# A change to a kernel

A Trainium2 kernel in Tile. Each change is traced through the code before it is run; then its result is given, and at the end why.

## The inputs

From the reference program:

~~~python
D_MODEL = 1024
BATCH = 1
SEQ = 256
DEPTH = 2
D_MIX = D_MODEL
D_POOL = D_MIX // 2
D_HGRN = D_MIX - D_POOL
POOL_WINDOWS = (2, 4, 8, 16)
N_POOL_GROUPS = len(POOL_WINDOWS)
POOL_GROUP_DIM = D_POOL // N_POOL_GROUPS
HGRN_HEADS = 4
HGRN_HEAD_DIM = D_HGRN // HGRN_HEADS
CHUNK = 64
D_IN = D_POOL + 4 * D_HGRN
D_FF = ((8 * D_MODEL // 3 + 127) // 128) * 128
ALPHA = (2.0 * DEPTH) ** 0.25
BETA = (8.0 * DEPTH) ** -0.25
LN_EPS = 1e-5
RMS_EPS = 1e-6
kernel_name = "macaron_pool_hgrn2_deepnorm_hybrid"
_drawn_inputs = setup_inputs
def setup_inputs(seed: int = 0) -> dict:
    key = jax.random.key(seed)
    ks = jax.random.split(key, 16)
    nrm = jax.random.normal
    f32 = jnp.float32
    x = nrm(ks[0], (BATCH, SEQ, D_MODEL), f32)
    w_in = nrm(ks[1], (DEPTH, D_MODEL, D_IN), f32) * D_MODEL ** -0.5
    pool_w = nrm(ks[2], (DEPTH, N_POOL_GROUPS, POOL_GROUP_DIM, POOL_GROUP_DIM), f32) * POOL_GROUP_DIM ** -0.5
    pool_scale = 1.0 + 0.02 * nrm(ks[3], (DEPTH, D_POOL), f32)
    lb_param = 0.5 * nrm(ks[4], (DEPTH, D_HGRN), f32)
    hgrn_norm_g = 1.0 + 0.02 * nrm(ks[5], (DEPTH, HGRN_HEAD_DIM), f32)
    w_out = nrm(ks[6], (DEPTH, D_MIX, D_MODEL), f32) * (D_MIX ** -0.5 * BETA)
    ffn1_gate = nrm(ks[7], (DEPTH, D_MODEL, D_FF), f32) * D_MODEL ** -0.5
    ffn1_up = nrm(ks[8], (DEPTH, D_MODEL, D_FF), f32) * D_MODEL ** -0.5
    ffn1_down = nrm(ks[9], (DEPTH, D_FF, D_MODEL), f32) * (D_FF ** -0.5 * BETA)
    ffn2_gate = nrm(ks[10], (DEPTH, D_MODEL, D_FF), f32) * D_MODEL ** -0.5
    ffn2_up = nrm(ks[11], (DEPTH, D_MODEL, D_FF), f32) * D_MODEL ** -0.5
    ffn2_down = nrm(ks[12], (DEPTH, D_FF, D_MODEL), f32) * (D_FF ** -0.5 * BETA)
    ln_g = 1.0 + 0.02 * nrm(ks[13], (DEPTH, 3, D_MODEL), f32)
    ln_b = 0.02 * nrm(ks[14], (DEPTH, 3, D_MODEL), f32)
    return {"x": x, "w_in": w_in, "pool_w": pool_w, "pool_scale": pool_scale, "lb_param": lb_param,
            "hgrn_norm_g": hgrn_norm_g, "w_out": w_out, "ffn1_gate": ffn1_gate, "ffn1_up": ffn1_up,
            "ffn1_down": ffn1_down, "ffn2_gate": ffn2_gate, "ffn2_up": ffn2_up, "ffn2_down": ffn2_down,
            "ln_g": ln_g, "ln_b": ln_b}
def setup_inputs(seed=0):
    import zlib
    import numpy as np
    out = dict(_drawn_inputs(seed))
    spreads = {}
    factors = {'pool_scale': 8.0, 'hgrn_norm_g': 8.0}
    for name, (base, spread) in spreads.items():
        noise = np.random.default_rng([zlib.crc32(name.encode()), seed]).standard_normal(out[name].shape)
        drawn = base * np.exp(spread * noise) if base else spread * noise
        out[name] = __import__('jax').numpy.asarray(drawn.astype(out[name].dtype))
    for name, factor in factors.items():
        out[name] = (out[name] * factor).astype(out[name].dtype)
    return out
~~~

## The kernel

This version passes the check below.

~~~python
from contextlib import ExitStack
import numpy as np
import concourse.bass as bass
import concourse.tile as tile
from concourse import mybir
from concourse.masks import make_identity
from concourse._compat import with_exitstack
F32 = mybir.dt.float32
F32R = mybir.dt.float32r
U8 = mybir.dt.uint8
AF = mybir.ActivationFunctionType
ALU = mybir.AluOpType
PSUM = bass.MemoryType.PSUM
P = 128
D = 1024
S = 256
DEPTH = 2
KT = D // P
DFF = 2816
GW = 256
NG = DFF // GW
NB = 5
NH = 4
ET = 1024
ALPHA = (2.0 * DEPTH) ** 0.25
LN_EPS = 1e-5
RMS_EPS = 1e-6
LEVELS = (128, 64, 32, 16, 8, 4, 2)
WINDOWS = (2, 4, 8, 16)
WOUT_ORDER = (4, 5, 6, 7, 0, 1, 2, 3)
TINY = 2.0 ** -60
NEG = -1e30
RAW, NW, NX, ND = 5, 8, 2, 5
AHEAD = 400
class Later:
    def __init__(self):
        self.clock, self.count, self.queue = 0, 0, []
    def __call__(self, slots, fn):
        self.queue.append((self.clock + slots, self.count, fn))
        self.count += 1
    def run(self, until):
        while self.queue:
            item = min(self.queue, key=lambda q: q[:2])
            if item[0] > until:
                return
            self.queue.remove(item)
            item[2]()
    def tick(self):
        self.clock += 1
        self.run(self.clock)
    def wait(self, ready):
        while not ready():
            item = min(self.queue, key=lambda q: q[:2])
            self.queue.remove(item)
            item[2]()
@with_exitstack
def trunk(ctx: ExitStack, tc: tile.TileContext, t, out: bass.AP):
    nc = tc.nc
    pool = lambda name, bufs, **kw: ctx.enter_context(tc.tile_pool(name=name, bufs=bufs, **kw))
    cp = pool("const", 1)
    rawp = pool("raw", RAW)
    wp = pool("w", NW)
    xp = pool("x", 3)
    xtp = pool("xt", 3)
    sp = pool("small", 2)
    gbp = pool("gb", 1)
    psa = pool("psa", 4, space=PSUM)
    psg = pool("psg", 2, space=PSUM)
    pst = pool("pst", 2, space=PSUM)
    ctx.enter_context(tc.manual_schedule(engines={mybir.EngineType.PE}))
    later = Later()
    def scoped(name):
        p = tc.tile_pool(name=name, bufs=1, side="right", reuse_waits="tile")
        return p, p.__enter__()
    def mm3(ps, lh, ll, wh, wl, start, stop):
        nc.tensor.matmul(ps, lh, wh, start=start, stop=False)
        nc.tensor.matmul(ps, lh, wl, start=False, stop=False)
        nc.tensor.matmul(ps, ll, wh, start=False, stop=stop)
        later.tick()
    def halves(dst_h, dst_l, src):
        nc.scalar.copy(dst_h, src)
        nc.vector.tensor_tensor(dst_l, src, dst_h.bitcast(F32), ALU.subtract)
    def weight(src, p=None, name="w", bufs=NW, cuts=1):
        p = p or wp
        raw = rawp.tile([P, ET], F32, name="raw")
        wh = p.tile([P, ET], F32R, name=name + "h", bufs=bufs)
        wl = p.tile([P, ET], F32R, name=name + "l", bufs=bufs)
        for c in range(cuts):
            cs = slice(c * ET // cuts, (c + 1) * ET // cuts)
            nc.sync.dma_start(raw[:, cs], src[:, cs])
            halves(wh[:, cs], wl[:, cs], raw[:, cs])
        return wh, wl
    x, xT = [None, None], [None, None]
    class Transposed:
        def __init__(self, nat, slots):
            self.h = xtp.tile([P, KT, P], F32R, name="xth")
            self.l = xtp.tile([P, KT, P], F32R, name="xtl")
            self.nat, self.done = nat, 0
            for n in slots:
                later(n, self.part)
        def part(self):
            c = self.done
            pt = pst.tile([P, 4, P], F32, name="pt")
            for k in range(4):
                nc.tensor.transpose(pt[:, k, :], self.nat[:, (4 * c + k) * P:(4 * c + k + 1) * P], ident)
            halves(self.h[:, 4 * c:4 * c + 4, :], self.l[:, 4 * c:4 * c + 4, :], pt)
            self.done = c + 1
    def project(hf, ps, ws):
        xt = xT[hf]
        for kt in range(KT):
            later.wait(lambda: xt.done > kt // 4)
            wh, wl = ws[kt // 2]
            cs = slice((kt % 2) * 512, (kt % 2) * 512 + 512)
            mm3(ps, xt.h[:, kt, :], xt.l[:, kt, :], wh[:, cs], wl[:, cs], kt == 0, kt == KT - 1)
    def load_x(hf):
        x[hf] = xp.tile([P, D], F32, name="x")
        for c in range(2):
            cs = slice(c * 512, c * 512 + 512)
            nc.sync.dma_start(x[hf][:, cs], t["x"][hf * P:(hf + 1) * P, cs])
    load_x(0)
    ident = cp.tile([P, P], F32, name="ident")
    make_identity(nc, ident)
    neghalf = cp.tile([P, NH], F32, name="neghalf")
    nc.gpsimd.memset(neghalf, -0.5)
    cumM = cp.tile([P, 9, P], F32R, name="cumM")
    masks = cp.tile([P, 896], U8, name="masks")
    dmask = cp.tile([P, 512], U8, name="dmask")
    bands = cp.tile([P, 3, 4, P], F32, name="bands")
    pscale = cp.tile([P, DEPTH, 4], F32, name="pscale")
    la = cp.tile([P, 512], F32, name="la")
    lm = cp.tile([P, 512], F32, name="lm")
    def load_consts():
        for j in range(2):
            n = 4 + j
            cm = rawp.tile([P, n, P], F32, name="raw", padded_shape=[P, 5, P])
            nc.sync.dma_start(cm, t["cumM"][:, 4 * j:4 * j + n, :])
            nc.scalar.copy(cumM[:, 4 * j:4 * j + n, :], cm)
        for dst, src, n in ((masks, t["masks"], 896), (dmask, t["dmask"], 512)):
            st = rawp.tile([P, n], F32, name="raw")
            nc.sync.dma_start(st, src)
            nc.vector.tensor_copy(dst, st)
        nc.sync.dma_start(bands, t["bands"])
        nc.sync.dma_start(pscale, t["pscale"])
    def load_gb(l, i):
        g = gbp.tile([P, D], F32, name="lng")
        b = gbp.tile([P, D], F32, name="lnb")
        nc.sync.dma_start(g, t["ln_g"][l, i:i + 1, :].to_broadcast([P, D]))
        nc.sync.dma_start(b, t["ln_b"][l, i:i + 1, :].to_broadcast([P, D]))
        return g, b
    def layer_norm(hf, accs, scale, gb, last=False):
        z = xp.tile([P, D], F32, name="x")
        st = sp.tile([P, 2, 6], F32, name="st")
        mv = sp.tile([P, 2], F32, name="mv")
        rs = sp.tile([P, 1], F32, name="rs")
        for c in range(2):
            cs = slice(c * 512, c * 512 + 512)
            nc.vector.scalar_tensor_tensor(z[:, cs], accs[c], scale, x[hf][:, cs], ALU.mult, ALU.add)
            nc.vector.bn_stats(st[:, c, :], z[:, cs])
        nc.vector.bn_aggr(mv, st.rearrange("p a b -> p (a b)"))
        nc.vector.tensor_scalar_add(rs, mv[:, 1:2], LN_EPS / ALPHA ** 2)
        nc.gpsimd.tensor_tensor(rs, rs, neghalf[:, 0:1], ALU.pow)
        for c in range(2):
            cs = slice(c * 512, c * 512 + 512)
            nc.vector.scalar_tensor_tensor(z[:, cs], z[:, cs], mv[:, 0:1], gb[0][:, cs], ALU.subtract, ALU.mult)
            nc.vector.scalar_tensor_tensor(z[:, cs], z[:, cs], rs, gb[1][:, cs], ALU.mult, ALU.add)
            if last:
                nc.sync.dma_start(out[hf * P:(hf + 1) * P, cs], z[:, cs])
        x[hf] = z
        if not last:
            xT[hf] = Transposed(z, (13, 14))
    class FFN:
        def __init__(self, l, w, ln_i, last, held=None):
            self.gu_src, self.dn_src, self.last = t["gu"][l, w], t["dn"][l, w], last
            self.held = held or scoped("ffn")
            self.p = self.held[1]
            self.accs = [None, None]
            self.gw, self.dw, self.ht = {}, {}, {}
            self.ln = (l, ln_i)
            self.gb = None
            self.n = 0
        def weights(self, g, cuts=1):
            ws = []
            for kq in range(4):
                extra = self.n % (NW + NX) >= NW
                ws.append(weight(self.gu_src[g, kq], *((self.p, "wx", NX) if extra else (wp, "w", NW)), cuts))
                self.n += 1
            self.gw[g] = ws
        def G(self, g, hf):
            if g not in self.gw:
                self.weights(g)
            ps = psg.tile([P, 2 * GW], F32, name="gu")
            project(hf, ps, self.gw[g])
            if g not in self.dw:
                self.dw[g] = [weight(self.dn_src[2 * g + i], self.p, "d", ND) for i in range(2)]
            sil = self.p.tile([P, GW], F32, name="sil", bufs=2)
            hn = self.p.tile([P, GW], F32, name="hn", bufs=2)
            with tc.high_priority(offset=AHEAD):
                nc.scalar.activation(sil, ps[:, 0:GW], AF.Silu)
                nc.vector.tensor_tensor(hn, sil, ps[:, GW:2 * GW], ALU.mult)
            later(2 if g == NG - 1 and hf == 1 else 6, lambda: self.T(g, hf, hn))
        def T(self, g, hf, hn):
            pt = pst.tile([P, 2, P], F32, name="pt")
            for i in range(2):
                nc.tensor.transpose(pt[:, i, :], hn[:, i * P:(i + 1) * P], ident)
            hth = self.p.tile([P, 2, P], F32R, name="hth", bufs=2)
            htl = self.p.tile([P, 2, P], F32R, name="htl", bufs=2)
            with tc.high_priority(offset=AHEAD):
                halves(hth, htl, pt)
            self.ht[g, hf] = (hth, htl)
        def D(self, g, hf):
            later.wait(lambda: (g, hf) in self.ht)
            hth, htl = self.ht[g, hf]
            if g == 0:
                self.accs[hf] = [psa.tile([P, 512], F32, name="acc") for _ in range(2)]
            if self.gb is None:
                self.gb = load_gb(*self.ln)
            dw = self.dw[g]
            for c in range(2):
                cs = slice(c * 512, c * 512 + 512)
                for i in range(2):
                    mm3(self.accs[hf][c], hth[:, i, :], htl[:, i, :], dw[i][0][:, cs], dw[i][1][:, cs],
                        g == 0 and i == 0, g == NG - 1 and i == 1)
            if g == NG - 1:
                layer_norm(hf, self.accs[hf], 0.5 / ALPHA, self.gb, self.last)
        def run(self):
            G, D = self.G, self.D
            G(0, 0)
            G(1, 0)
            D(0, 0)
            G(0, 1)
            D(1, 0)
            for s in range(2, NG):
                G(s, 0)
                D(s - 2, 1)
                G(s - 1, 1)
                D(s, 0)
            G(NG - 1, 1)
            D(NG - 2, 1)
            D(NG - 1, 1)
    def lower_bounds():
        pr = rawp.tile([P, 2, 512], F32, name="raw")
        for i in range(2):
            nc.sync.dma_start(pr[:, i, :], t["lb"][i:i + 1, :].to_broadcast([P, 512]))
        p0, p1 = pr[:, 0, :], pr[:, 1, :]
        m, r = la, lm
        nc.vector.tensor_tensor(m, p0, p1, ALU.max)
        for p in (p0, p1):
            nc.vector.tensor_tensor(p, p, m, ALU.subtract)
            nc.scalar.activation(p, p, AF.Exp)
        nc.vector.tensor_tensor(m, p0, p1, ALU.add)
        nc.vector.reciprocal(r, m)
        for p in (p0, p1):
            nc.vector.tensor_tensor(p, p, r, ALU.mult)
        nc.vector.tensor_tensor(p1, p0, p1, ALU.add)
        nc.vector.tensor_tensor(p1, p1, p0, ALU.subtract)
        nc.vector.tensor_scalar(p0, p1, -1.0, 1.0, ALU.mult, ALU.add)
        for dst, v in ((m, p1), (r, p0)):
            nc.vector.tensor_scalar_max(dst, v, TINY)
            nc.scalar.activation(dst, dst, AF.Ln)
            nc.vector.tensor_scalar(v, v, 0.0, NEG, ALU.is_le, ALU.mult)
            nc.vector.tensor_tensor(dst, dst, v, ALU.add)
    def log_sigmoid(dst, src, tmp):
        nc.scalar.activation(tmp, src, AF.Abs)
        nc.scalar.activation(tmp, tmp, AF.Exp, scale=-1.0)
        nc.scalar.activation(tmp, tmp, AF.Ln, bias=1.0)
        nc.vector.scalar_tensor_tensor(dst, src, 0.0, tmp, ALU.min, ALU.subtract)
    def mixer(l, before):
        win = t["win"][l]
        W = {}
        def block(b, hf):
            if b not in W:
                W[b] = [weight(win[b, kq]) for kq in range(4)]
            ps = psg.tile([P, 512], F32, name="gu")
            project(hf, ps, W[b])
            return ps
        before.held[0].__exit__(None, None, None)
        guard, mp = scoped("mix")
        ps_f0 = block(0, 0)
        tc.keep_in_program_order(nc.scalar.preload_act_table_set("natural_log_exp_and_others"))
        if l == 0:
            load_consts()
        pw = mp.tile([P, 4, P], F32, name="pw")
        nc.sync.dma_start(pw, t["pw"][l])
        gn = mp.tile([P, P], F32, name="gn")
        nc.sync.dma_start(gn, t["gn"][l:l + 1, :].to_broadcast([P, P]))
        lf, kn, qn, v, sg, u, mt = ([None, None] for _ in range(7))
        kT, qT, A256, Pm, P01 = [None, None], [None, None], [None, None], [None, None], [None]
        def mixed(hf):
            mt[hf] = (xtp.tile([P, KT, P], F32R, name="xth"), xtp.tile([P, KT, P], F32R, name="xtl"))
            return mt[hf]
        def post_f(hf, ps):
            f = mp.tile([P, 512], F32, name="tA", bufs=2)
            nc.scalar.copy(f, ps)
            tmp = mp.tile([P, 512], F32, name="tB", bufs=2)
            ls = mp.tile([P, 512], F32, name="tC", bufs=2)
            log_sigmoid(ls, f, tmp)
            if l > 0:
                nc.vector.tensor_tensor(ls, ls, lm, ALU.add)
            kn[hf] = mp.tile([P, 512], F32, name="kn")
            nc.vector.tensor_tensor(f, ls, f, ALU.subtract)
            nc.scalar.activation(kn[hf], f, AF.Exp)
            if l > 0:
                nc.vector.tensor_tensor(tmp, ls, la, ALU.subtract)
                nc.vector.tensor_tensor(ls, ls, la, ALU.max)
                nc.scalar.activation(tmp, tmp, AF.Abs)
                nc.scalar.activation(tmp, tmp, AF.Exp, scale=-1.0)
                nc.scalar.activation(tmp, tmp, AF.Ln, bias=1.0)
                nc.vector.tensor_tensor(ls, ls, tmp, ALU.add)
            lh = mp.tile([P, 512], F32R, name="lh", bufs=2)
            ll = mp.tile([P, 512], F32R, name="ll", bufs=2)
            halves(lh, ll, ls)
            lf[hf] = (lh, ll)
            def go():
                kT[hf] = flip(kn[hf], "kT")
            later(13, go)
        def flip(nat, name):
            pt = pst.tile([P, NH, P], F32, name="pt")
            for h in range(NH):
                nc.tensor.transpose(pt[:, h, :], nat[:, h * P:(h + 1) * P], ident)
            o = mp.tile([P, NH, P], F32, name=name)
            nc.vector.tensor_copy(o, pt)
            return o
        def post_q(hf, ps):
            A256[hf] = mp.tile([P, NH, P], F32, name=f"A{hf}")
            q = mp.tile([P, 512], F32, name="tA", bufs=2)
            nc.scalar.activation(q, ps, AF.Copy, scale=float(P) ** -0.5)
            def go():
                qT[hf] = flip(q, "qT")
                later(4, lambda: diagonal(hf))
                for h in range(NH):
                    later(2 + 2 * h, lambda h=h: decays(hf, h))
                later(10, lambda: grams(hf, 0))
                later(15, lambda: grams(hf, 1))
                if hf == 1:
                    later(20, cross)
            later(3, go)
        def diagonal(hf):
            Pm[hf] = mp.tile([P, NH, P], F32, name="Pm", bufs=2)
            nc.gpsimd.memset(Pm[hf], 0.0)
            pd = psa.tile([P, NH, P], F32, name="acc")
            for h in range(NH):
                nc.tensor.matmul(pd[:, h, :], kT[hf][:, h, :], qT[hf][:, h, :], start=True, stop=True)
            nc.vector.copy_predicated(Pm[hf], dmask.rearrange("p (h t) -> p h t", h=NH), pd)
        Es = [[None, None], [None, None]]
        def order(hf):
            return ([0, 1, 2, 3, 5, 6, 7], 4) if hf == 0 else ([0, 1, 2, 3, 4, 5, 6], 7)
        def decays(hf, h):
            lh, ll = lf[hf]
            hp, j = h // 2, h % 2
            if j == 0:
                Es[hf][hp] = mp.tile([P, 2, 8, P], F32, name="E", bufs=2)
            E = Es[hf][hp]
            hs = slice(h * P, (h + 1) * P)
            for c in range(2):
                pe = psa.tile([P, 4, P], F32, name="acc")
                m0 = 4 * c + c * hf
                nc.tensor.matmul(pe, lh[:, hs], cumM[:, m0:m0 + 4, :], start=True, stop=False)
                nc.tensor.matmul(pe, ll[:, hs], cumM[:, m0:m0 + 4, :], start=False, stop=True)
                nc.scalar.activation(E[:, j, 4 * c:4 * c + 4, :], pe, AF.Exp)
            if j == 0:
                return
            pairs = slice(2 * hp, 2 * hp + 2)
            idx, x256 = order(hf)
            for i in range(7):
                B = LEVELS[i]
                half = B // 2
                view = lambda a: a.rearrange("p j (n b) -> p j n b", b=B)
                e = view(E[:, :, idx[i], :])
                for src, sl in ((kT, slice(0, half)), (qT, slice(half, B))):
                    s_ = view(src[hf][:, pairs, :])
                    nc.vector.tensor_tensor(e[:, :, :, sl], e[:, :, :, sl], s_[:, :, :, sl], ALU.mult)
            nc.vector.tensor_tensor(A256[hf][:, pairs, :], E[:, :, x256, :],
                                    (kT if hf == 0 else qT)[hf][:, pairs, :], ALU.mult)
        def grams(hf, hp):
            E = Es[hf][hp]
            pairs = slice(2 * hp, 2 * hp + 2)
            idx, x256 = order(hf)
            for n in range(0, 7, 4):
                ps = psa.tile([P, 4, 2, 64], F32, name="acc")
                levels = range(n, min(n + 4, 7))
                view = lambda a, B: a.rearrange("p j (n b) -> p j n b", b=B)
                for i in levels:
                    B = LEVELS[i]
                    e = view(E[:, :, idx[i], :], B)
                    for j in range(2):
                        nc.tensor.matmul(ps[:, i - n, j, :], E[:, j, idx[i], :], e[:, j, :, B // 2:B],
                                         start=True, stop=True)
                for i in levels:
                    B = LEVELS[i]
                    nc.vector.copy_predicated(
                        view(Pm[hf][:, pairs, :], B)[:, :, :, B // 2:B],
                        masks[:, i * P:(i + 1) * P].rearrange("p (j n b) -> p j n b", j=2, b=B // 2),
                        ps[:, i - n].rearrange("p j (n b) -> p j n b", b=B // 2))
        def cross():
            px = psa.tile([P, NH, P], F32, name="acc")
            for h in range(NH):
                nc.tensor.matmul(px[:, h, :], A256[0][:, h, :], A256[1][:, h, :], start=True, stop=True)
            P01[0] = mp.tile([P, NH, P], F32, name="P01")
            nc.scalar.copy(P01[0], px)
        def post_v(hf, ps):
            v[hf] = mp.tile([P, 512], F32, name="v", bufs=2)
            nc.scalar.copy(v[hf], ps)
        def post_g(hf, ps):
            g = mp.tile([P, 512], F32, name="tA", bufs=2)
            nc.scalar.copy(g, ps)
            tmp = mp.tile([P, 512], F32, name="tB", bufs=2)
            s_ = mp.tile([P, 512], F32, name="sg", bufs=2)
            log_sigmoid(s_, g, tmp)
            nc.scalar.activation(s_, s_, AF.Exp)
            nc.vector.tensor_tensor(s_, s_, g, ALU.mult)
            for h in range(NH):
                nc.gpsimd.tensor_tensor(s_[:, h * P:(h + 1) * P], s_[:, h * P:(h + 1) * P], gn, ALU.mult)
            sg[hf] = s_
            later(7, lambda: output(hf))
        def output(hf):
            po = psa.tile([P, NH, P], F32, name="acc")
            for h in range(NH):
                hs = slice(h * P, (h + 1) * P)
                nc.tensor.matmul(po[:, h, :], Pm[hf][:, h, :], v[hf][:, hs], start=True, stop=hf == 0)
                if hf == 1:
                    nc.tensor.matmul(po[:, h, :], P01[0][:, h, :], v[0][:, hs], start=False, stop=True)
            sq = mp.tile([P, NH, P], F32, name="tB", bufs=2)
            nc.scalar.activation(sq, po, AF.Square)
            ms = sp.tile([P, NH], F32, name="ms")
            nc.vector.tensor_reduce(ms, sq, mybir.AxisListType.X, ALU.add)
            nc.vector.tensor_scalar(ms, ms, 1.0 / P, RMS_EPS, ALU.mult, ALU.add)
            nc.gpsimd.tensor_tensor(ms, ms, neghalf, ALU.pow)
            y = mp.tile([P, NH, P], F32, name="y", bufs=2)
            for h in range(NH):
                nc.vector.scalar_tensor_tensor(y[:, h, :], po[:, h, :], ms[:, h:h + 1],
                                               sg[hf][:, h * P:(h + 1) * P], ALU.mult, ALU.mult)
            def go():
                mixed(hf)
                pt = pst.tile([P, NH, P], F32, name="pt")
                for h in range(NH):
                    nc.tensor.transpose(pt[:, h, :], y[:, h, :], ident)
                halves(mt[hf][0][:, 4:8, :], mt[hf][1][:, 4:8, :], pt)
                ready[hf] += 1
            later(9, go)
        ready = [0, 0]
        def post_u(hf, ps):
            u[hf] = mp.tile([P, 512], F32, name="u", bufs=2)
            nc.scalar.copy(u[hf], ps)
            def pooled():
                pp = pst.tile([P, 4, P], F32, name="pt")
                for g in range(4):
                    gs = slice(g * P, (g + 1) * P)
                    if hf == 0:
                        nc.tensor.matmul(pp[:, g, :], u[0][:, gs], bands[:, 0, g, :], start=True, stop=True)
                    else:
                        nc.tensor.matmul(pp[:, g, :], u[1][:, gs], bands[:, 1, g, :], start=True, stop=False)
                        nc.tensor.matmul(pp[:, g, :], u[0][:, gs], bands[:, 2, g, :], start=False, stop=True)
                pl = mp.tile([P, 4, P], F32, name="pl")
                nc.scalar.copy(pl, pp)
                later(4, lambda: mapped(pl))
            def mapped(pl):
                py = pst.tile([P, 4, P], F32, name="pt")
                for g in range(4):
                    nc.tensor.matmul(py[:, g, :], pw[:, g, :], pl[:, g, :], start=True, stop=True)
                yt = mp.tile([P, 4, P], F32, name="yt")
                for g in range(4):
                    nc.vector.tensor_scalar_mul(yt[:, g, :], py[:, g, :], pscale[:, l, g:g + 1])
                halves(mt[hf][0][:, 0:4, :], mt[hf][1][:, 0:4, :], yt)
                ready[hf] += 1
            later(3, pooled)
        post_f(0, ps_f0)
        post_q(0, block(1, 0))
        post_f(1, block(0, 1))
        post_q(1, block(1, 1))
        for b, post in ((2, post_v), (3, post_g), (4, post_u)):
            for hf in range(2):
                post(hf, block(b, hf))
        if l == 0:
            lower_bounds()
        gb = load_gb(l, 1)
        ws = {kt: weight(t["wout"][l, kt]) for kt in WOUT_ORDER}
        for hf in range(2):
            accs = [psa.tile([P, 512], F32, name="acc") for _ in range(2)]
            for n, kt in enumerate(WOUT_ORDER):
                later.wait(lambda: ready[hf] > n // 4)
                for c in range(2):
                    cs = slice(c * 512, c * 512 + 512)
                    mm3(accs[c], mt[hf][0][:, kt, :], mt[hf][1][:, kt, :], ws[kt][0][:, cs], ws[kt][1][:, cs],
                        n == 0, n == KT - 1)
            layer_norm(hf, accs, 1.0 / ALPHA, gb)
        guard.__exit__(None, None, None)
    xT[0] = Transposed(x[0], (0, 0))
    later.run(0)
    f = FFN(0, 0, 0, False)
    f.weights(0, 2)
    load_x(1)
    xT[1] = Transposed(x[1], (4, 6))
    f.run()
    for l in range(DEPTH):
        mixer(l, f)
        last = l == DEPTH - 1
        f = FFN(l, 1, 2, last)
        f.run()
        if not last:
            f = FFN(l + 1, 0, 0, False, f.held)
            f.run()
    f.held[0].__exit__(None, None, None)
def _constants():
    i = np.arange(P)
    s, tt = i[:, None], i[None, :]
    cum = np.zeros((P, 9, P), np.float32)
    masks = np.zeros((P, 7, 2, 64), np.float32)
    mats = []
    for n, B in enumerate(LEVELS):
        mid = (tt // B) * B + B // 2
        second = tt >= mid
        mats.append(np.where(second, (s >= mid) & (s <= tt), (s > tt) & (s < mid)))
        ok = (s // B == tt // B) & (s % B < B // 2) & (tt % B >= B // 2)
        cols = i[(i % B) >= B // 2]
        masks[:, n, :, :] = ok[:, None, cols]
    after, upto = s > tt, s <= tt
    for n, m in enumerate(mats[:4] + [after] + mats[4:] + [upto]):
        cum[:, n] = m
    dmask = np.broadcast_to(np.eye(P, dtype=np.float32)[:, None, :], (P, 4, P)).reshape(P, 512)
    bands = np.zeros((P, 3, 4, P), np.float32)
    for g, w in enumerate(WINDOWS):
        near = (s <= tt) & (tt - s < w)
        eye = (s == tt).astype(np.float32)
        bands[:, 0, g] = near / np.minimum(tt + 1, w).astype(np.float32) - eye
        bands[:, 1, g] = near / np.float32(w) - eye
        bands[:, 2, g] = (tt + P - s < w) / np.float32(w)
    return cum, masks.reshape(P, 896), dmask, bands
def _layout(inputs):
    a = {k: np.asarray(v) for k, v in inputs.items()}
    def gu(gate, up):
        both = np.stack([gate, up], axis=2).reshape(DEPTH, KT // 2, 2, P, 2, NG, GW)
        return both.transpose(0, 5, 1, 3, 2, 4, 6).reshape(DEPTH, NG, KT // 2, P, ET)
    w_in = a["w_in"].reshape(DEPTH, KT // 2, 2, P, NB, 512)[:, :, :, :, [2, 1, 3, 4, 0]]
    cum, masks, dmask, bands = _constants()
    return {
        "x": a["x"].reshape(S, D),
        "gu": np.stack([gu(a["ffn1_gate"], a["ffn1_up"]), gu(a["ffn2_gate"], a["ffn2_up"])], axis=1),
        "dn": np.stack([a["ffn1_down"], a["ffn2_down"]], axis=1).reshape(DEPTH, 2, DFF // P, P, D),
        "win": w_in.transpose(0, 4, 1, 3, 2, 5).reshape(DEPTH, NB, KT // 2, P, ET),
        "wout": a["w_out"].reshape(DEPTH, KT, P, D),
        "pw": a["pool_w"].transpose(0, 2, 1, 3),
        "pscale": a["pool_scale"].reshape(DEPTH, 4, P).transpose(2, 0, 1),
        "lb": a["lb_param"],
        "gn": a["hgrn_norm_g"],
        "ln_g": a["ln_g"],
        "ln_b": a["ln_b"],
        "cumM": cum,
        "masks": masks,
        "dmask": dmask,
        "bands": bands,
    }
def kernel(**inputs):
    import concourse.bacc as bacc
    from concourse.bass_utils import run_bass_kernel_spmd
    nc = bacc.Bacc("TRN2", target_bir_lowering=False, num_devices=1, dynamic_dma_scratch_size=1024)
    arrays, aps = {}, {}
    for name, v in _layout(inputs).items():
        v = np.ascontiguousarray(v)
        arrays[f"in_{name}"] = v
        aps[name] = nc.dram_tensor(f"in_{name}", v.shape, mybir.dt.from_np(v.dtype), kind="ExternalInput").ap()
    out = nc.dram_tensor("out_0", (S, D), F32, kind="ExternalOutput").ap()
    with tile.TileContext(nc) as tc:
        trunk(tc, aps, out)
    r = run_bass_kernel_spmd(nc, [arrays], core_ids=[0])
    return np.asarray(r.results[0]["out_0"]).reshape(1, S, D)
~~~

## The check

Each version is built for the chip and then run in the instruction-level simulator with its race detector on. The run must end, and the outputs must be finite and agree with the reference within bounds. A version can fail by a data race, a semaphore race, a deadlock, NaN or inf, wrong values, a read of memory that it has not written, or a refusal by the build. The simulator fills memory that was never written with NaN and refuses most reads of bytes that still belong to an earlier tile. Tile gives a tile its slot at its first write; tiles of one tag take their slots in the order in which the code first writes them, while other ready work may be reordered; a deadlock over slots is found when the kernel is built.

## Change 1, to the kernel above

~~~diff
--- before.py
+++ after.py
@@ -30,7 +30,7 @@
 WOUT_ORDER = (4, 5, 6, 7, 0, 1, 2, 3)
 TINY = 2.0 ** -60
 NEG = -1e30
-RAW, NW, NX, ND = 5, 8, 2, 5
+RAW, NW, NX, ND = 5, 8, 2, 6
 AHEAD = 400
 class Later:
     def __init__(self):
@@ -117,6 +117,7 @@
         for c in range(2):
             cs = slice(c * 512, c * 512 + 512)
             nc.sync.dma_start(x[hf][:, cs], t["x"][hf * P:(hf + 1) * P, cs])
+    nc.scalar.preload_act_table_set("silu_and_others")
     load_x(0)
     ident = cp.tile([P, P], F32, name="ident")
     make_identity(nc, ident)
@@ -167,10 +168,11 @@
                 nc.sync.dma_start(out[hf * P:(hf + 1) * P, cs], z[:, cs])
         x[hf] = z
         if not last:
-            xT[hf] = Transposed(z, (13, 14))
+            xT[hf] = Transposed(z, (15, 17) if hf else (13, 15))
     class FFN:
-        def __init__(self, l, w, ln_i, last, held=None):
+        def __init__(self, l, w, ln_i, first=False, last=False, held=None):
             self.gu_src, self.dn_src, self.last = t["gu"][l, w], t["dn"][l, w], last
+            self.first = first
             self.held = held or scoped("ffn")
             self.p = self.held[1]
             self.accs = [None, None]
@@ -197,13 +199,13 @@
             with tc.high_priority(offset=AHEAD):
                 nc.scalar.activation(sil, ps[:, 0:GW], AF.Silu)
                 nc.vector.tensor_tensor(hn, sil, ps[:, GW:2 * GW], ALU.mult)
-            later(2 if g == NG - 1 and hf == 1 else 6, lambda: self.T(g, hf, hn))
+            later(6, lambda: self.T(g, hf, hn))
         def T(self, g, hf, hn):
             pt = pst.tile([P, 2, P], F32, name="pt")
             for i in range(2):
                 nc.tensor.transpose(pt[:, i, :], hn[:, i * P:(i + 1) * P], ident)
-            hth = self.p.tile([P, 2, P], F32R, name="hth", bufs=2)
-            htl = self.p.tile([P, 2, P], F32R, name="htl", bufs=2)
+            hth = self.p.tile([P, 2, P], F32R, name="hth", bufs=3)
+            htl = self.p.tile([P, 2, P], F32R, name="htl", bufs=3)
             with tc.high_priority(offset=AHEAD):
                 halves(hth, htl, pt)
             self.ht[g, hf] = (hth, htl)
@@ -225,18 +227,33 @@
         def run(self):
             G, D = self.G, self.D
             G(0, 0)
-            G(1, 0)
-            D(0, 0)
-            G(0, 1)
-            D(1, 0)
-            for s in range(2, NG):
+            if self.first:
+                G(0, 1)
+                D(0, 0)
+                G(1, 0)
+                D(0, 1)
+                G(2, 0)
+                D(1, 0)
+            else:
+                G(1, 0)
+                D(0, 0)
+                G(0, 1)
+                D(1, 0)
+                G(2, 0)
+                D(0, 1)
+            G(1, 1)
+            D(2, 0)
+            for s in range(3, NG - 1):
                 G(s, 0)
                 D(s - 2, 1)
                 G(s - 1, 1)
                 D(s, 0)
+            G(NG - 1, 0)
+            G(NG - 2, 1)
+            D(NG - 1, 0)
             G(NG - 1, 1)
-            D(NG - 2, 1)
-            D(NG - 1, 1)
+            for g in range(NG - 3, NG):
+                D(g, 1)
     def lower_bounds():
         pr = rawp.tile([P, 2, 512], F32, name="raw")
         for i in range(2):
@@ -326,14 +343,15 @@
             nc.scalar.activation(q, ps, AF.Copy, scale=float(P) ** -0.5)
             def go():
                 qT[hf] = flip(q, "qT")
-                later(4, lambda: diagonal(hf))
+                later(5, lambda: diagonal(hf))
+                lag = 3 + 6 * l
                 for h in range(NH):
-                    later(2 + 2 * h, lambda h=h: decays(hf, h))
-                later(10, lambda: grams(hf, 0))
-                later(15, lambda: grams(hf, 1))
+                    later(lag + 2 * h, lambda h=h: decays(hf, h))
+                later(lag + 8, lambda: grams(hf, 0))
+                later(lag + 13, lambda: grams(hf, 1))
                 if hf == 1:
-                    later(20, cross)
-            later(3, go)
+                    later(lag + 17, cross)
+            later(4, go)
         def diagonal(hf):
             Pm[hf] = mp.tile([P, NH, P], F32, name="Pm", bufs=2)
             nc.gpsimd.memset(Pm[hf], 0.0)
@@ -452,7 +470,7 @@
                         nc.tensor.matmul(pp[:, g, :], u[0][:, gs], bands[:, 2, g, :], start=False, stop=True)
                 pl = mp.tile([P, 4, P], F32, name="pl")
                 nc.scalar.copy(pl, pp)
-                later(4, lambda: mapped(pl))
+                later(5, lambda: mapped(pl))
             def mapped(pl):
                 py = pst.tile([P, 4, P], F32, name="pt")
                 for g in range(4):
@@ -462,7 +480,7 @@
                     nc.vector.tensor_scalar_mul(yt[:, g, :], py[:, g, :], pscale[:, l, g:g + 1])
                 halves(mt[hf][0][:, 0:4, :], mt[hf][1][:, 0:4, :], yt)
                 ready[hf] += 1
-            later(3, pooled)
+            later(5, pooled)
         post_f(0, ps_f0)
         post_q(0, block(1, 0))
         post_f(1, block(0, 1))
@@ -484,20 +502,21 @@
                         n == 0, n == KT - 1)
             layer_norm(hf, accs, 1.0 / ALPHA, gb)
         guard.__exit__(None, None, None)
-    xT[0] = Transposed(x[0], (0, 0))
-    later.run(0)
-    f = FFN(0, 0, 0, False)
-    f.weights(0, 2)
+    f = FFN(0, 0, 0, first=True)
+    with tc.manual_schedule(engines={mybir.EngineType.Activation, mybir.EngineType.DVE}):
+        xT[0] = Transposed(x[0], (0, 0))
+        later.run(0)
+        f.weights(0, 2)
     load_x(1)
-    xT[1] = Transposed(x[1], (4, 6))
+    xT[1] = Transposed(x[1], (5, 7))
     f.run()
     for l in range(DEPTH):
         mixer(l, f)
         last = l == DEPTH - 1
-        f = FFN(l, 1, 2, last)
+        f = FFN(l, 1, 2, last=last)
         f.run()
         if not last:
-            f = FFN(l + 1, 0, 0, False, f.held)
+            f = FFN(l + 1, 0, 0, held=f.held)
             f.run()
     f.held[0].__exit__(None, None, None)
 def _constants():
~~~

### Trace

1. Hunks in order.
   - `ND` 5→6: tags "dh" and "dl" of the ffn pool.
   - New `nc.scalar.preload_act_table_set("silu_and_others")` before `load_x(0)`.
   - `Transposed` delays after a layer norm: (13,15) for half 0, (15,17) for half 1. These touch tags xth/xtl and pt.
   - `FFN.__init__` takes `first`, `last` and `held` by keyword.
   - The T delay is always 6.
   - hth/htl go 2→3.
   - `run` has a new order for start and tail.
   - `post_q` has new delays, with `lag` 3 or 9 by layer. These touch kT, qT, E, Pm, P01 and acc.
   - `mapped` and `pooled` move to 5 and 5: pl, yt, pt.
   - The start creates the FFN first and runs the first transposes and `f.weights(0, 2)` under a nested `manual_schedule` for Activation and DVE. `xT[1]` moves to (5,7).

2. Space, bytes per partition.
   - Const is 512+32+4608+896+512+6144+32+2048+2048 = 16832.
   - raw 20480, w 65536, x 12288, xt 24576, small 320, gb 8192. The left side is 148224.
   - New ffn pool: wx 16384, d 2·6·4096 = 49152, sil+hn 4096, hth+htl 6144, in all 75776. The total is 224000.
   - The mix pool, unchanged: pw 2048, gn 512, tA/tB/tC 12288, kn 2048, lh/ll 8192, kT+qT 4096, A0+A1 4096, Pm 4096, E 16384, P01 2048, v, sg, y, u 16384, pl+yt 4096, in all 76288.
   - The two pools use the same side in turn, since `before.held[0].__exit__` precedes `scoped("mix")`. The passing program already fits 224512, more than the new ffn total, so space closes.

3. Does the new `run` visit every pair once, with G before D? NG = 11.
   - Half 0 of G: 0, 1, 2, then 3..9, then 10. Half 1 of G: 0, 1, then s-1 = 2..8, then 9, 10.
   - D half 0: 0, 1, 2, 3..9, 10. D half 1: 0, then s-2 = 1..7, then 8, 9, 10.
   - Each is complete and ascending, so `start` at g == 0 and `stop` at g == NG-1 still bracket each accumulation. The four acc tiles occupy four psa slots, one group to a bank.

4. Down weights. Three groups fit in six slots.
   - dw[3] is first written after G(3,0). dw[0] was last read by D(0,1), earlier in both starts.
   - dw[6] follows G(6,0) and needs dw[3]; D(3,1) comes at s = 5, earlier.
   - dw[10] needs dw[7]; D(7,1) comes in trip s = 9. The tail then holds 8, 9 and 10, exactly six tiles.
   - Every release precedes its request in PE order, so there is no cycle.

5. Gate/up weights: ten slots, four per group.
   - In the first run gw[0] ends at G(0,1), before G(1,0).
   - gw[2] with gw[1] needs eight, and gw[3] comes after G(1,1).
   - gw[10] comes after G(8,1), with gw[9] live. This closes too.

6. hth/htl, three slots. G takes 8 ticks, D takes 4, T fires 6 after its G.
   - First run: T(0,0) at 14, D(0,0) 16-20, T(0,1) at 22, D(0,1) 28-32, T(1,0) at 34, D(1,0) 40-44, T(2,0) at 46, D(2,0) 52-56, T(1,1) at 58, D(1,1) 64-68.
   - Tail, T order (9,0), (8,1), (10,0), (9,1), (10,1). T(9,1) fires 2 ticks into G(10,1); D(9,0) and D(10,0) are done.
   - T(10,1) fires two ticks into D(9,1). The slot three places back belonged to (8,1), read by D(8,1) just before.
   - hn has two slots and G ends lie at least 8 ticks apart, more than T's 6. All releases are earlier.

7. Transposed parts.
   - Half 0's layer norm follows D(10,0). Then G(10,1) is 8 ticks, D(8,1) reaches 12, D(9,1) 16. Parts fire at 13 and 15, with T(10,1) at 14. Both are done before the next phase reads xT[0].
   - Half 1: parts at 15 and 17. The mixer's `block(0, 1)` starts at 16 and needs the second part at kt = 4, tick 20. An FFN's G(0,1) starts at 20.
   - The xth slot three writers back is free. In the mixer the order is xT0, xT1, mt0, mt1 (old xT0, last read by block(4,0) ending at 72; mt1 is written at 80), new xT0 (old xT1), new xT1 (mt0, read by the finished half-0 output projection).
   - z shares three x slots: old x[0] is read out before half 1's z is written.

8. Mixer, single-slot kT and qT: could half 1 need slots that half 0's decays still hold? Ticks from its start:
   - post_f(0) at 8 gives kT[0] at 21. post_q(0) at 16 gives qT[0] at 20, diagonal at 25.
   - Layer 0, lag 3: decays at 23, 25, 27, 29; grams at 31 and 36. Layer 1, lag 9: decays at 29, 31, 33, 35; grams at 37 and 42.
   - Half 1: qT at 36, kT at 37. The last decays of half 0, at 35, precedes both by a tick or more.
   - The first kT read is at 25, after 21. Diagonal(1) at 41 follows 37.

9. Tags E, Pm, P01 and tA.
   - Half 1's first E: 39 or 45, against grams(0,0) at 31 or 37. Second: 43 or 49, against grams(0,1) at 36 or 42. Both are freed first.
   - Grams half 1 end at 52 or 58, cross runs at 56 or 62. `output(1)` is at 71, `output(0)` at 63, so Pm and P01 exist.
   - tA: q(0), read at 20, gives its slot to q(1) at 32. The memset of Pm at diagonal precedes every grams of that half.

10. Pool branch. `post_u(0)` at 72, pooled 77, mapped 82; post_u(1) at 80, pooled 85, mapped 90.
   - `mixed(0)` runs at 72 and `mixed(1)` at 80, so mt is set before mapped.
   - The single pl is read at 82 before its rewrite at 85. The output projection needs ready[0] > 1 at tick 88, reached at 82.

11. Startup.
   - `f` exists before `f.weights`; four raws fit in five slots. In forced order Activation does two transposed copies, then eight cuts, each waiting only on PE or DMA. The DVE subtracts follow likewise. Neither waits on a later instruction.
   - `xT[1]` parts at 5 and 7 precede G(0,1), which begins at 8.
   - How nested `manual_schedule` contexts combine is not printed; data dependencies are tracked either way.

12. The preload. The Trainium skill lists some set names but not this one, and says the back end puts a load before every activation that needs one, so a drifting preload cannot change values. Whether the name exists is not shown; the form matches `"natural_log_exp_and_others"`. The calls `FFN(0, 0, 0, first=True)`, `last=last` and `held=f.held` match the signature.

13. Weighing. No fault was found. The riskiest access is half 1's qT rewrite at tick 36 in layer 1, one tick after `decays(0, 3)`; `lag = 3 + 6 * l` with `later(4, go)` keeps that order. Remaining doubt sits on the set name and the nested schedule context. The forecast is a pass.

Verdict before the run: it passes the check (chance of passing: 87 in 100).

### Result

The version passed the check.

## Why change 1 passed

A near version deadlocked:

~~~text
DeadlockException: Deadlock detected!
Tile lng_2500 (needed by I-2502, InstDMACopy from kernel.py::148) is waiting for a slot of tag 'lng' (without tag= or offset=, a tile's tag is its name) of pool 'gb' (bufs=1); all of that tag's slots are held by lng_261.
Tile lnb_2501 (needed by I-2503, InstDMACopy from kernel.py::149) is waiting for a slot of tag 'lnb' (without tag= or offset=, a tile's tag is its name) of pool 'gb' (bufs=1); all of that tag's slots are held by lnb_262.
[cut]
~~~

From that version to this one:

~~~diff
--- before.py
+++ after.py
@@ -31,5 +31,5 @@
 TINY = 2.0 ** -60
 NEG = -1e30
-RAW, NW, NX, ND = 5, 8, 2, 5
+RAW, NW, NX, ND = 5, 8, 2, 6
 AHEAD = 400
 class Later:
~~~

The place most likely to break is the new tail of `run`. It does `G(NG - 1, 0)` and `D(NG - 1, 0)` before `for g in range(NG - 3, NG): D(g, 1)`, so groups 8, 9 and 10 of the down weights are alive together. Each group has two tiles per tag, which makes six. `ND = 6` holds them exactly.

With `ND = 5` the second tile of group 10 needs the slot of group 8's first tile. That slot frees only after `D(8, 1)`. PE is in manual order, and `D(10, 0)`, which needs that second tile, stands ahead of `D(8, 1)`: a cycle. Elsewhere five suffice. In trip s the second tile of group s takes group s-2's first slot, which `D(s - 2, 1)` frees before `D(s, 0)`.

The printed message names only "lng" and "lnb". The holder lng_261 is likely the first FFN's scale tile, and lng_2500 likely the mixer's `load_gb(l, 1)`. The first FFN's `layer_norm` calls for both halves come after `D(10, 0)`, so they never finish and never free the single slot. A line about the tag "dh" would be in the cut part. The rule comes from the stated slot behaviour and the code: in a forced order, a slot's release must not sit behind an instruction that needs a tile which has only that slot to wait for.

On a chip. No chip run of this version is shown, and a pass in the simulator leaves that open.

The trace in hindsight. The forecast was right. Step 4 decided it: it counted the tail's groups 8, 9 and 10 as "exactly six tiles" and matched them to six slots. Step 13 named the qT rewrite as riskiest, which is sound, but the near version shows the down-weight slots had no margin. The pass settles two open doubts as far as the build and simulator go: the set name "silu_and_others" in step 12, and the nested `manual_schedule` in step 11, whose combination is not printed.

To carry over. When a forced PE order is changed so that one stream's last uses come later, count the weight tiles live at the tail, not only in the steady loop, and compare with the tag's `bufs`. A deadlock message may name a downstream tag rather than the one that is short.
